# A change to a kernel

A Trainium2 kernel in Tile for eight cores. Each change is traced through the code before it is run; then its result is given, and at the end why.

## The inputs

From the reference program:

~~~python
D_MODEL = 1024
BATCH = 1
SEQ = 1024
DEPTH = 1
GRID_W = 64
CTX_LEN = 256
MIX_W = D_MODEL
F_GROUPS = 4
F_DIM = D_MODEL // 8
FOURIER_W = F_GROUPS * F_DIM
GDN_HEADS = 4
GDN_DK = D_MODEL // 8
GDN_DV = D_MODEL // 8
QK_W = GDN_HEADS * GDN_DK
V_W = GDN_HEADS * GDN_DV
IN_W = FOURIER_W + 2 * QK_W + 2 * V_W + 4 * GDN_HEADS
SHORT_CONV = 3
CHUNK = 64
D_FF = ((8 * D_MODEL // 3 + 127) // 128) * 128
EPS = 1e-6
kernel_name = "hybrid_fourier_gdn_convglu_dit"
_drawn_inputs = setup_float32
def setup_float32(seed: int = 0) -> dict:
    key = jax.random.key(0)
    ks = jax.random.split(key, 20)
    f32 = jnp.float32
    def nrm(k, shape, s):
        return jax.random.normal(k, shape, f32) * s
    L = DEPTH
    x = nrm(ks[0], (BATCH, SEQ, D_MODEL), 1.0)
    c = nrm(ks[1], (BATCH, D_MODEL), 1.0)
    ctx = nrm(ks[2], (BATCH, CTX_LEN, D_MODEL), 1.0)
    c_ctx = nrm(ks[3], (D_MODEL,), 1.0)
    w_ada = nrm(ks[4], (L, D_MODEL, 6 * D_MODEL), 0.5 * D_MODEL ** -0.5)
    b_ada = nrm(ks[5], (L, 6 * D_MODEL), 0.02)
    g_pre_mix = 1.0 + nrm(ks[6], (L, D_MODEL), 0.1)
    g_post_mix = 1.0 + nrm(ks[7], (L, D_MODEL), 0.1)
    g_pre_ffn = 1.0 + nrm(ks[8], (L, D_MODEL), 0.1)
    g_post_ffn = 1.0 + nrm(ks[9], (L, D_MODEL), 0.1)
    w_in = nrm(ks[10], (L, D_MODEL, IN_W), D_MODEL ** -0.5)
    w_qkv_conv = nrm(ks[11], (L, SHORT_CONV, 2 * QK_W + V_W), SHORT_CONV ** -0.5)
    a_log = jnp.log(jax.random.uniform(ks[12], (L, 2, GDN_HEADS), f32, minval=1.0, maxval=16.0))
    dt = jnp.exp(jax.random.uniform(ks[13], (L, 2, GDN_HEADS), f32,
                                    minval=math.log(1e-3), maxval=math.log(1e-1)))
    dt_bias = dt + jnp.log(-jnp.expm1(-dt))
    g_gdn = 1.0 + nrm(ks[14], (L, GDN_DV), 0.1)
    w_fourier = nrm(ks[15], (L, F_GROUPS, F_DIM, F_DIM), F_DIM ** -0.5)
    w_out = nrm(ks[16], (L, MIX_W, D_MODEL), MIX_W ** -0.5)
    w_up = nrm(ks[17], (L, D_MODEL, 2 * D_FF), D_MODEL ** -0.5)
    w_dwc = nrm(ks[18], (L, 3, 3, D_FF), 1.0 / 3.0)
    w_down = nrm(ks[19], (L, D_FF, D_MODEL), D_FF ** -0.5)
    return {"x": x, "c": c, "ctx": ctx, "c_ctx": c_ctx, "w_ada": w_ada, "b_ada": b_ada,
            "g_pre_mix": g_pre_mix, "g_post_mix": g_post_mix, "g_pre_ffn": g_pre_ffn,
            "g_post_ffn": g_post_ffn, "w_in": w_in, "w_qkv_conv": w_qkv_conv, "a_log": a_log,
            "dt_bias": dt_bias, "g_gdn": g_gdn, "w_fourier": w_fourier, "w_out": w_out,
            "w_up": w_up, "w_dwc": w_dwc, "w_down": w_down}
def setup_float32(seed=0):
    import zlib
    import numpy as np
    out = dict(_drawn_inputs(seed))
    spreads = {}
    factors = {'ctx': 19.384, 'c_ctx': 21.404, 'g_gdn': 2.798}
    for name, (base, spread) in spreads.items():
        noise = np.random.default_rng([zlib.crc32(name.encode()), seed]).standard_normal(out[name].shape)
        drawn = base * np.exp(spread * noise) if base else spread * noise
        out[name] = __import__('jax').numpy.asarray(drawn.astype(out[name].dtype))
    for name, factor in factors.items():
        out[name] = (out[name] * factor).astype(out[name].dtype)
    return out
def setup_inputs():
    return {k: jnp.asarray(v).astype(jnp.bfloat16) for k, v in setup_float32(0).items()}
~~~

## The kernel

This version passes the check below. Parts that the changes do not touch are left out, as marked.

~~~python
import numpy as np
import ml_dtypes
from concourse import mybir
import concourse.bass as bass
BF = mybir.dt.bfloat16
F32 = mybir.dt.float32
ACT = mybir.ActivationFunctionType
ALU = mybir.AluOpType
G = [list(range(8))]
NC = 10
CT = (128, 128, 96)
LEVELS = (2, 4, 8, 16, 32, 64)
def input_shard_spec():
    return {
        "a_log": (None, "hbm", ("core_a", "core_b")),
        "dt_bias": (None, "hbm", ("core_a", "core_b")),
        "w_dwc": (None, None, None, ("core_a", "core_b", "hbm")),
    }
def _bf(a):
    return np.ascontiguousarray(a.astype(np.float32).astype(ml_dtypes.bfloat16))
def _constants():
    i = np.arange(128)
# ... lines 23 to 52 left out
def kernel(tc, ins, outs):
# ... lines 54 to 65 left out
    mm = nc.tensor.matmul
    V, S, P = nc.vector, nc.scalar, nc.gpsimd
    ld = nc.sync.dma_start
    def T(pool, shape, dt=BF, name=None, tag="", bufs=None, offset=None):
        kw = {} if offset is None else {"offset": offset}
        return pool.tile(shape, dt, name=name, tag=tag or name, bufs=bufs, **kw)
    with tc.sbuf_pool(name="cp", bufs=1) as cp, tc.sbuf_pool(name="xp", bufs=1) as xp, \
            tc.sbuf_pool(name="hp", bufs=1) as hp, tc.sbuf_pool(name="wp", bufs=1) as wp, \
            tc.psum_pool(name="pp", bufs=8) as pp:
        def ps(name="ps"):
            return pp.tile([128, 512], F32, name=name, tag="ps")
# ... lines 77 to 80 left out
        mod2 = T(cp, [2, 256], BF, "mod2")
        mod2_all = T(cp, [2, 8, 256], BF, "mod2_all")
        u_my = T(cp, [128, 512], BF, "u_my")
        u_all = T(cp, [128, 8, 512], BF, "u_all")
# ... lines 85 to 92 left out
        rawr = [T(wp, [128, 8, 130], BF, f"rawr{t}", offset=30720 + 2080 * t) for t in range(3)]
        permt = T(cp, [128, 259], BF, "permt")
        perm, ident = permt[:, 0:128], permt[:, 128:256]
        cbf = T(cp, [128, cbf_np.shape[1]], BF, "cbf")
        cf = T(cp, [128, 256], F32, "cf")
# ... lines 98 to 110 left out
        with tc.collective(replica_groups=G, shared_outs=[t[:] for t in [mod1_all, modc_all, mod2_all, u_all, orecv, abr] + rawr + h2_all], sems=20) as cc:
            sems = list(cc.sems)
            def allgather(dst, src):
                sem = sems.pop()
                n = cc.remote_dma_broadcast_einops(dst, src, remote_sem=sem, repeat="R p f -> S p R f")
                cc.wait_inc(sem, n, acquire=[dst])
            def alltoall(dst, src):
                sem = sems.pop()
                n = cc.remote_dma_broadcast_einops(dst, src, remote_sem=sem, rearrange="R p S f -> S p R f")
                cc.wait_inc(sem, n, acquire=[dst])
# ... lines 121 to 125 left out
            ld(out=wada1[:], in_=ins["w_ada"][0][:, bass.ds(pid * 256, 256)].rearrange("(p k) n -> p k n", p=128))
            ld(out=permt[:], in_=perm_d[bass.ds(pid, 1)].rearrange("o p f -> (o p) f"))
            brow = T(cp, [24, 2, 128], BF, "brow")
            ld(out=brow[0:16, 0, :], in_=ins["b_ada"][0][0:2048].rearrange("(t p) -> t p", p=128))
# ... lines 130 to 146 left out
            ce = T(cp, [128, 2, 8], F32, "ce")
            c2 = T(cp, [128, 8, 2], BF, "c2")
            wq = T(wp, [128, 8, 3, 512], BF, "wq", offset=0)
            cst = T(cp, [128, 8, 256], BF, "cst")
            wf = T(cp, [128, 4, 128], BF, "wf")
            g8 = T(cp, [8, 256], BF, "g8")
            b2 = T(cp, [2, 256], BF, "b2")
            gg = T(cp, [128, 128], BF, "gg")
            dwr = T(cp, [9, 352], BF, "dwr")
            def more_loads(ts):
                for t in ts:
                    ld(out=wq[:, :, t, :], in_=w_in[0][:, 512 * (t + 1):512 * (t + 2)].rearrange("(k p) n -> p k n", p=128))
                if 0 in ts:
                    return
                ld(out=cf[:], in_=cf_d[:])
                ld(out=cbf[:], in_=cbf_d[:])
                ld(out=sel[0:32], in_=sel_d[:].rearrange("p (c t) -> p c t", c=10))
            def later_loads():
                ld(out=cst[:], in_=cs_d[bass.ds(pid, 1)].rearrange("o p (r n) -> (o p) r n", r=8))
                ld(out=wf[:], in_=ins["w_fourier"][0].rearrange("g m d -> m g d"))
                ld(out=brow[0:16, 1, :], in_=ins["b_ada"][0][3072:5120].rearrange("(t p) -> t p", p=128))
                ld(out=brow[16:24, 1, :], in_=ins["g_pre_ffn"][0].rearrange("(t p) -> t p", p=128))
                ld(out=g8[0:4, :], in_=ins["g_post_mix"][0].rearrange("(t n) -> t n", t=4))
                ld(out=g8[4:8, :], in_=ins["g_post_ffn"][0].rearrange("(t n) -> t n", t=4))
                ld(out=b2[:], in_=ins["b_ada"][0:1, bass.ds((pid // 4) * 2048 + pid * 256 + 2048, 256)].broadcast_to([2, 256]))
                ld(out=gg[:], in_=ins["g_gdn"][0:1, :].broadcast_to([128, 128]))
                ld(out=dwr[:], in_=ins["w_dwc"][0].rearrange("a b n -> (a b) n"))
                ld(out=wu[:], in_=w_in[0][:, 0:512].rearrange("(k p) n -> p k n", p=128))
                ld(out=wz[:], in_=w_in[0][:, 2048:2560].rearrange("(k p) n -> p k n", p=128))
            bcol = T(cp, [128, 2, 24], F32, "bcol")
            A1 = T(cp, [128, 8, 2], F32, "A1")
            B1 = T(cp, [128, 8, 2], F32, "B1")
            ss = T(cp, [128, 16], F32, "ss")
            rs = T(cp, [128, 16], F32, "rs")
            junk = T(cp, [128, 1024], BF, "junk")
            junk2 = T(cp, [128, 1024], BF, "junk2")
            hT = T(hp, [128, 8, 256], BF, "hT", offset=15360)
            hTo = T(cp, [128, 8, 130], BF, "hTo")
            hb = T(cp, [128, 8, 2], F32, "hb")
            wab = T(cp, [128, 8, 2], BF, "wab")
# ... lines 187 to 196 left out
            ET = T(wp, [128, NC, 256], BF, "ET", offset=43008)
            chunks = ((0, 256, 1), (256, 512, 259), (768, 512, 771))
            slot = [dd * (7 - 2 * i) + i for i in range(8)]
            def rstd(dst, src, n, w):
                p = dst.shape[0]
                V.tensor_scalar(dst, src, 1.0 / n, 1e-6, op0=ALU.mult, op1=ALU.add)
                P.tensor_tensor(dst, dst, mhalf[0:p].broadcast_to([p, w]), op=ALU.pow)
            def sumsq(src, col, act):
                p = src.shape[0]
                if act:
                    S.activation(junk[0:p], src, ACT.Square, accum_out=ss[0:p, col:col + 1])
                else:
                    V.scalar_tensor_tensor(junk2[0:p], src, 1.0, src, op0=ALU.mult, op1=ALU.mult, accum_out=ss[0:p, col:col + 1])
            def modulated(act, dst, src, kk, s):
                if act:
                    S.activation(dst, src, ACT.Identity, scale=A1[:, kk, s:s + 1], bias=B1[:, kk, s:s + 1])
                else:
                    V.tensor_scalar(dst, src, A1[:, kk, s:s + 1], B1[:, kk, s:s + 1], op0=ALU.mult, op1=ALU.add)
            ET_ = mybir.EngineType
            with tc.manual_schedule(engines={ET_.PE, ET_.Activation, ET_.DVE, ET_.SP}):
# ... lines 217 to 222 left out
                V.tensor_scalar(ce[:], ce[:], 0.5, 0.5, op0=ALU.mult, op1=ALU.add)
                V.tensor_tensor(c2[:].rearrange("p k s -> p s k"), c2r[:], ce[:], op=ALU.mult)
                for i in range(6):
                    V.memset(Xl[i][:], 0.0)
                pm = ps("pm")
                for j in range(2):
                    for k in range(8):
                        mm(pm[:, 2 * j:2 * j + 2], wada1[:, k, j * 128:(j + 1) * 128], c2[:, k, :], start=k == 0, stop=k == 7)
                V.tensor_copy(mod1[:], pm[:, 0:4])
                allgather(mod1_all[:], mod1[:])
                sumsq(xo[:], 10, True)
                S.copy(wq[0:1, 0, 1, 0:1], junk[0:1, 0:1])
                more_loads((1, 0))
                pb = ps("pb")
                mm(pb[:, 0:24], brow[:, 0, :], ident[0:24, 0:24], start=True, stop=True)
                V.tensor_copy(bcol[:, 0, :], pb[:, 0:24])
                def warm1(n):
                    pwm = ps("pwm")
                    for i in range(n):
                        mm(pwm[:, 0:128], onesb[:], onesb[:], start=True, stop=True)
                warm1(30)
                sumsq(xh[:], 11, False)
                sumsq(xt[0][:], 0, True)
                sumsq(xt[1][:], 1, True)
                rstd(rs[:, 10:11], ss[:, 10:11], 1024, 1)
                rstd(rs[0:2, 11:12], ss[0:2, 11:12], 1024, 1)
                Pdo = T(cp, [128, 128], BF, "Pd", bufs=3)
                V.tensor_scalar(Pdo[:], ident, rs[:, 10:11], None, op0=ALU.mult)
                dh = T(cp, [2, 2], BF, "dh")
                V.tensor_scalar(dh[:], ident[0:2, 0:2], rs[0:2, 11:12], None, op0=ALU.mult)
                pto = [ps(f"pto{q}") for q in range(4)]
                for kk in range(8):
# ... lines 255 to 258 left out
                m1v = mod1_all[:].rearrange("p r (j s) -> p (r j) s", s=2)
                bv = lambda a: bcol[:, 0, a:a + 8].unsqueeze(2).broadcast_to([128, 8, 2])
                V.tensor_tensor(A1[:], m1v[:, 8:16, :], bv(8), op=ALU.add)
                V.scalar_tensor_tensor(A1[:], A1[:], 1.0, bv(16), op0=ALU.add, op1=ALU.mult)
# ... lines 263 to 265 left out
                for kk in (0, 2, 1, 3, 4, 6, 5, 7):
                    modulated((kk // 2) % 2, hTo[:, kk, 1:129], pto[kk // 2][:, (kk % 2) * 128:(kk % 2 + 1) * 128], kk, 0)
                V.tensor_tensor(hb[:], ph.rearrange("p (k s) -> p k s", s=2), A1[:, :, 0:1].broadcast_to([128, 8, 2]), op=ALU.mult)
                V.tensor_tensor(hb[:], hb[:], B1[:, :, 0:1].broadcast_to([128, 8, 2]), op=ALU.add)
                V.tensor_tensor(hTo[:, :, 0:130:129], hb[:], permt[:, 257:259].unsqueeze(1).broadcast_to([128, 8, 2]), op=ALU.mult)
                pdc = []
                for c in range(2):
                    Pdc = T(cp, [128, 128], BF, "Pd", bufs=3)
                    V.tensor_scalar(Pdc[:], perm, rs[:, c:c + 1], None, op0=ALU.mult)
                    pdc.append(Pdc)
                pab = ps("pab")
                for k in range(8):
                    mm(pab[:, 0:16], hTo[:, k, 1:129], wab16[:, k, :], start=k == 0, stop=k == 7)
                V.tensor_copy(absend[:].rearrange("p (h d) t -> p t d h", d=2), pab[:, 0:16].rearrange("p (t d h) -> p t d h", t=2, d=2))
                alltoall(abr[:], absend[:])
# ... lines 281 to 295 left out
                def own(t):
                    for b in range(2):
                        pk = ps("pk")
                        for h in range(2):
                            for k in range(8):
                                mm(pk[:, 130 * h:130 * h + 130], wq[:, k, t, (2 * b + h) * 128:(2 * b + h + 1) * 128], hTo[:, k, :], start=k == 0, stop=k == 7)
                        dst = send[t][:, 4 * b:4 * b + 4, :].rearrange("p (h d) n -> p h d n", d=2)
                        srcv = pk[:, 0:260].rearrange("p (h n) -> p h n", h=2)
                        for d in range(2):
                            (S.copy if b else V.tensor_copy)(dst[:, :, d, :], srcv[:, :, ::-1] if d else srcv)
                    alltoall(rawr[t][:], send[t][:])
# ... lines 307 to 315 left out
                V.tensor_copy(y[:, 0, :], abv[:, 0, :])
                V.tensor_scalar(y[:, 1, :], abv[:, 1, :], bias[:, 1:2], None, op0=ALU.add)
                ya = T(cp, [128, 2, NC], F32, "ya")
                S.activation(ya[:, 1, :], y[:, 1, :], ACT.Abs)
# ... lines 320 to 343 left out
                for t in (1, 0, 2):
                    for j in range(3):
                        V.tensor_scalar(cdg[:, 3 * t + j, :], ident, cwf[:, t, j:j + 1], None, op0=ALU.mult)
                own(2)
                prw = ps("prw")
# ... lines 349 to 351 left out
                cj = T(cp, [128, NC], F32, "cj")
                V.tensor_scalar(cj[:], gcc, -1.0, None, op0=ALU.mult)
                ex = T(cp, [128, 3, NC], F32, "ex")
                V.tensor_copy(ex[:, 0, :], gcc)
                V.tensor_tensor(ex[:, 1, :], gl, gcc, op=ALU.subtract)
                V.tensor_copy(ex[:, 2, :], gl)
                S.activation(ex[:], ex[:], ACT.Exp)
                V.tensor_scalar(ex[:, 0, :], ex[:, 0, :], -1.0, None, op0=ALU.mult)
                def context(t):
                    pr = ps("pr")
                    for k in range(8):
                        mm(pr[:, 0:256], wq[:, k, t, bass.ds(hh * 128, 128)], hT[:, k, :], start=k == 0, stop=k == 7)
                    S.copy(rawp[:, t, 1:257], pr[:, 0:256])
                context(1)
                context(2)
                wu = T(wp, [128, 8, 512], BF, "wu", offset=0)
                wz = T(wp, [128, 8, 512], BF, "wz", offset=8192)
                V.tensor_copy(cst[0:1, 0, 0:1], gv[0:1, 0:1])
                later_loads()
            eqT = T(xp, [128, NC, 128], BF, "eqT", offset=16384)
            def decays(c):
                q0 = 0 if c >= 2 else 128
                pe = ps("pe")
                mm(pe[:, q0:384 - q0], sel[:, c, :], Rr[:].unsqueeze(1).broadcast_to([128, 3 - q0 // 64, 128]), start=True, stop=False)
                mm(pe[:, q0:256], ident, maskadd[:, q0:256], start=False, stop=True)
                S.activation(ET[:, c, q0:256], pe[:, q0:256], ACT.Exp, bias=cj[:, c:c + 1])
                if c >= 2:
                    S.activation(eqT[:, c, :], pe[:, 256:384], ACT.Exp)
# ... lines 380 to 384 left out
            sq = T(cp, [128, NC, 2, 128], BF, "sq")
            def silu2(dst, src, tag, view=lambda a: a):
                th = T(cp, [128, 512], F32, "th", tag=tag)
                n = src.shape[-1]
                S.activation(th[:, 0:n], src, ACT.Tanh, scale=0.5)
                V.scalar_tensor_tensor(dst, view(th[:, 0:n]), 1.0, view(src), op0=ALU.add, op1=ALU.mult)
            def conv(ci):
                t0, n, r0 = chunks[ci]
                c0, c1 = t0 // 128, (t0 + n) // 128
                for t in (1, 0, 2) if ci else (1, 2):
# ... lines 395 to 404 left out
                    dst = vT[:, c0:c1, :] if t == 2 else kq[:, c0:c1, t, :]
                    silu2(dst, pc[:, 0:n], ("junk", "junk2")[(t + ci) % 2], lambda a: a.rearrange("p (c t) -> p c t", t=128))
                    if t == (0 if ci else 1):
                        w0 = 0 if ci else 1
                        V.tensor_tensor(sq[:, c0:c1, w0:2], kq[:, c0:c1, w0:2], kq[:, c0:c1, w0:2], op=ALU.mult)
            def norms(ci):
# ... lines 411 to 423 left out
                V.tensor_tensor(kd[:, c0:c1], ex[:, 1, c0:c1], cb[:, c0:c1], op=ALU.mult)
                P.tensor_tensor(prt[:, c0:c1, w0:2], sse[:, c0:c1, w0:2], expo[:, w0:2].unsqueeze(1).broadcast_to([128, c1 - c0, 2 - w0]), op=ALU.pow)
            for _ in conv(0):
                pass
# ... lines 428 to 439 left out
            def front():
                for _ in conv(2):
                    yield
                yield
                norms(2)
                yield
                for c in range(6, NC):
                    decays(c)
                    yield
            GA = T(cp, [128, NC, 3, 128], BF, "GA")
            F = T(cp, [128, NC, 2, 128], BF, "F")
            QD = T(cp, [128, NC, 128], BF, "QD")
            UWs = []
            def UW():
                if not UWs:
                    UWs.append(T(cp, [128, NC, 2, 128], BF, "UW", tag="sq"))
                return UWs[0]
            MT = T(hp, [128, NC, 128], BF, "MT", offset=15360)
            RT = T(hp, [128, NC, 128], BF, "RT", offset=17920)
            TT = T(cp, [128, NC, 128], BF, "TT")
            Tm = T(cp, [128, NC, 128], BF, "Tm")
            def prep(c):
# ... lines 462 to 466 left out
                if c >= 2:
                    P.tensor_tensor(QD[:, c, :], kq[:, c, 0, :], eqT[:, c, :], op=ALU.mult)
                pkt = ps("pkt")
                pkb = pkt[:].bitcast(BF)
# ... lines 471 to 476 left out
                else:
                    V.tensor_scalar(F[:, c, 1, :], pkb[:, 0:128], ex[:, 0, c:c + 1], None, op0=ALU.mult)
            state, ready, done = [None], set(), [0]
            def scan(c):
                Sp = state[0]
                if c < NC - 1:
                    pst = ps("pst")
                    mm(pst[:, 0:128], GA[:, c, 0, :], UW()[:, c, 0, :], start=True, stop=c == 0)
                    if c:
                        mm(pst[:, 0:128], MT[:, c, :], Sp[:], start=False, stop=True)
                    Sn = T(cp, [128, 128], BF, "Sn", bufs=3)
                    V.tensor_copy(Sn[:], pst[:, 0:128])
                    state[0] = Sn
                if c >= 2:
                    po = ps("po")
                    mm(po[:, 0:128], GA[:, c, 1, :], UW()[:, c, 0, :], start=True, stop=False)
                    mm(po[:, 0:128], RT[:, c, :], Sp[:], start=False, stop=True)
                    i = c - 2
                    S.activation(osend[:, bass.ds(dd * (7 - 2 * i) + i, 1), :], po[:, 0:128].unsqueeze(1), ACT.Copy, scale=prt[:, c, 0:1])
            def batch(b0, nb, add):
                v3 = lambda t: t[:, b0:b0 + nb, :]
                bcm = lambda m: m.unsqueeze(1).broadcast_to([128, nb, 128])
                half = lambda t, s, h: v3(t).rearrange("p c (b o s) -> p c b o s", o=2, s=s)[:, :, :, h, :]
                one = lambda t, c, s, h: t[:, b0 + c, :].rearrange("p (b o s) -> p b o s", o=2, s=s)[:, :, h, :]
# ... lines 501 to 512 left out
                for lv, s in enumerate(LEVELS):
                    X = Xl[lv]
                    px = ps("px")
                    pv4 = lambda t: t[:, 0:nb * 64].rearrange("p (c b s) -> p c b s", c=nb, s=s)
                    for c in range(nb):
                        mm(px[:, c * 64:(c + 1) * 64], GA[:, b0 + c, 2, :], one(Tm, c, s, 0), start=True, stop=True)
                    V.tensor_tensor(half(X, s, 0), pv4(px), lvm[lv].rearrange("p (b s) -> p b s", s=s).unsqueeze(1).broadcast_to([128, nb, 64 // s, s]), op=ALU.mult)
                    yield
                    if lv < 5:
                        pd = ps("pd")
                        for c in range(nb):
                            mm(pd[:, c * 64:(c + 1) * 64], TT[:, b0 + c, :], one(X, c, s, 0), start=True, stop=False)
                            mm(pd[:, c * 64:(c + 1) * 64], ident, one(Tm, c, s, 0), start=False, stop=True)
                        S.copy(half(Tm, s, 0), pv4(pd))
                    pdt = ps("pdt")
                    for c in range(nb):
                        mm(pdt[:, c * 64:(c + 1) * 64], X[:, b0 + c, :], one(TT, c, s, 1), start=True, stop=add)
                        if not add:
                            mm(pdt[:, c * 64:(c + 1) * 64], ident, one(TT, c, s, 1), start=False, stop=True)
                    if add:
                        V.tensor_tensor(half(TT, s, 1), pv4(pdt), half(TT, s, 1), op=ALU.add)
                    else:
                        S.copy(half(TT, s, 1), pv4(pdt))
                    yield
                def uw(c, w, act):
                    puw = ps("puw")
                    for e in range(w):
                        mm(puw[:, 256 * e:256 * e + 256], TT[:, c + e, :], F[:, c + e, :, :], start=True, stop=True)
                    dst, srcv = UW()[:, c:c + w, :, :], puw[:, 0:256 * w].rearrange("p (c a b) -> p c a b", c=w, a=2)
                    (S.copy if act else V.tensor_copy)(dst, srcv)
                def mr(c, w):
                    pw = ps("pw")
                    n = 2 if c >= 2 else 1
                    for e in range(w):
                        mm(pw[:, 256 * e:256 * e + 128 * n], UW()[:, c + e, 1, :], GA[:, c + e, 0:n, :], start=True, stop=n == 1)
                        if n == 2:
                            mm(pw[:, 256 * e + 128:256 * e + 256], ident, QD[:, c + e, :], start=False, stop=True)
                    for e in range(w):
                        if c + e < NC - 1:
                            V.scalar_tensor_tensor(MT[:, c + e, :], ident, ex[:, 2, c + e:c + e + 1], pw[:, 256 * e:256 * e + 128], op0=ALU.mult, op1=ALU.add)
                    if n == 2:
                        S.copy(RT[:, c:c + w, :], pw[:, 0:256 * w].rearrange("p (c a b) -> p c a b", c=w, a=2)[:, :, 1, :])
                def go(c, w):
                    ready.update(range(c, c + w))
                    while done[0] in ready:
                        scan(done[0])
                        done[0] += 1
                if add:
                    uw(0, 2, False)
                    yield
                    uw(2, 2, True)
                    mr(0, 2)
                    yield
                    uw(4, 2, True)
                    mr(2, 2)
                    yield
                    go(0, 2)
                    yield
                    mr(4, 2)
                    yield
                    go(2, 2)
                    yield
                    go(4, 2)
                    yield
                else:
                    uw(6, 1, False)
                    uw(7, 1, True)
                    yield
                    mr(6, 1)
                    uw(8, 1, True)
                    yield
                    mr(7, 1)
                    go(6, 1)
                    yield
                    uw(9, 1, False)
                    mr(8, 1)
                    go(7, 1)
                    yield
                    mr(9, 1)
                    go(8, 1)
                    yield
                    go(9, 1)
            yTf = T(cp, [128, 4, 128], BF, "yTf")
            yTd = T(cp, [128, 4, 128], BF, "yTd")
            bc = T(cp, [128, 2, 1024], BF, "bc")
            A2 = T(cp, [128, 8], F32, "A2")
            B2 = T(cp, [128, 8], F32, "B2")
            zs = T(cp, [128, 512], BF, "zs")
            wadac = T(cp, [128, 8, 256], BF, "wadac", tag="wada1")
            wout = T(xp, [128, 8, 1024], BF, "wout", offset=0)
            wup = T(cp, [128, 2, 8, 352], BF, "wup")
            def gate_z():
                pz = ps("pz")
                for k in range(8):
                    mm(pz[:], hTo[:, k, 1:129], wz[:, k, :], start=k == 0, stop=k == 7)
                    if k % 2 and k < 7:
                        yield
                V.tensor_scalar(gg[:], gg[:], 0.5, None, op0=ALU.mult)
                silu2(zs[:], pz[:], "junk")
                P.tensor_tensor(zs[:].rearrange("p (h e) -> p h e", h=4), zs[:].rearrange("p (h e) -> p h e", h=4), gg[:].unsqueeze(1).broadcast_to([128, 4, 128]), op=ALU.mult)
                yield
            def fourier(gis):
                AB = AB_[0]
                for gi in gis:
                    pl = ps("pl")
                    for r in range(8):
                        mm(pl[:, 0:256], u_all[:, r, gi * 128:(gi + 1) * 128], cst[:, r, :], start=r == 0, stop=r == 7)
                        if r == 3:
                            yield
                    cl = T(cp, [128, 256], BF, "cl", bufs=2)
                    S.copy(cl[:], pl[:, 0:256])
                    yield
                    py = ps("py")
                    mm(py[:, 0:128], AB[:, 0, gi * 128:(gi + 1) * 128], cl[:, 0:128], start=True, stop=False)
                    mm(py[:, 0:128], AB[:, 1, gi * 128:(gi + 1) * 128], cl[:, 128:256], start=False, stop=True)
                    V.tensor_copy(yTf[:, gi, :], py[:, 0:128])
                    yield
            AB_, wadar = [], []
            def filler():
                pu = ps("pu")
                for k in range(8):
                    mm(pu[:], hTo[:, k, 1:129], wu[:, k, :], start=k == 0, stop=k == 7)
                    if k == 3:
                        yield
                S.copy(u_my[:], pu[:])
                allgather(u_all[:], u_my[:])
                V.tensor_copy(wadac[0:1, 0, 0:1], u_my[0:1, 0:1])
                V.tensor_copy(wout[0:1, :, 0:1], u_my[0:1, 0:8].unsqueeze(2))
                V.tensor_copy(wup[0:1, :, 0, 0:1], u_my[0:1, 0:2].unsqueeze(2))
                ld(out=wadac[:], in_=ins["w_ada"][0][:, bass.ds(pid * 256 + 3072, 256)].rearrange("(p k) n -> p k n", p=128))
                for k in range(8):
                    ld(out=wout[:, k, :], in_=ins["w_out"][0][k * 128:(k + 1) * 128, :])
                for t in (1, 0):
                    ld(out=wup[:, t], in_=ins["w_up"][0][:, bass.ds(pid * 352 + 2816 * t, 352)].rearrange("(k p) n -> p k n", p=128))
                yield
                for _ in gate_z():
                    yield
                AB = T(cp, [128, 2, 512], BF, "AB", tag="junk2")
                AB_.append(AB)
                for t, tab in ((0, ccos), (1, csin)):
                    pf = ps("pf")
                    mm(pf[:], tab, wf[:].rearrange("m g d -> m (g d)"), start=True, stop=True)
                    S.copy(AB[:, t, :], pf[:])
                    yield
                for _ in fourier((0,)):
                    yield
                pmc = ps("pmc")
                for j in range(2):
                    for k in range(8):
                        mm(pmc[:, j:j + 1], wadac[:, k, j * 128:(j + 1) * 128], c2[:, k, 0:1], start=k == 0, stop=k == 7)
                V.tensor_copy(modc[:], pmc[:, 0:2])
                allgather(modc_all[:], modc[:])
                wadar.append(T(cp, [128, 8, 256], BF, "wadar", tag="wada1"))
                ld(out=wadar[0][:], in_=ins["w_ada"][0][:, bass.ds((pid // 4) * 2048 + pid * 256 + 2048, 256)].rearrange("(p k) n -> p k n", p=128))
                for j in (0, 2):
                    V.tensor_copy(wdn()[0:2, 4:8, j, 0:1], modc[0:2, 0:1].unsqueeze(2).broadcast_to([2, 4, 1]))
                down_loads(range(4, 8))
                yield
                pb2 = ps("pb2")
                mm(pb2[:, 0:24], brow[:, 1, :], ident[0:24, 0:24], start=True, stop=True)
                V.tensor_copy(bcol[:, 1, :], pb2[:, 0:24])
                yield
                for _ in fourier((1, 2, 3)):
                    yield
            wd = ins["w_down"][0].rearrange("(r n) m -> n r m", r=8)
            wdn_ = []
            def wdn():
                if not wdn_:
                    wdn_.append(T(wp, [128, 8, 3, 1024], BF, "wdn", offset=0))
                return wdn_[0]
            def down_loads(rs_):
                for r in rs_:
                    ld(out=wdn()[:, r, 0:2, :], in_=wd[0:256, r].rearrange("(c p) m -> p c m", p=128))
                    ld(out=wdn()[0:96, r, 2, :], in_=wd[256:352, r])
            gens = {"a": batch(0, 6, True), "w": front(), "b": batch(6, 4, False), "f": filler()}
            order = "aawawawawa" + "awwwwffa" + "babfabfabfabfabfabf" + "abfabf" * 20
            for key in order:
                next(gens[key], None)
            for _ in gens["b"]:
                pass
            alltoall(orecv[:], osend[:])
            pm2 = ps("pm2")
            for k in range(8):
                mm(pm2[0:2, 0:256], c2[:, k, 0:1].broadcast_to([128, 2]), wadar[0][:, k, :], start=k == 0, stop=k == 7)
            m2 = T(cp, [2, 256], F32, "m2")
            V.tensor_tensor(m2[:], pm2[0:2, 0:256], b2[:], op=ALU.add)
            pgt = ps("pgt")
            mm(pgt[0:2, 0:256], permt[0:8, 256:257].broadcast_to([8, 2]), g8[:], start=True, stop=True)
            V.tensor_tensor(mod2[:], m2[:], pgt[0:2, 0:256], op=ALU.mult)
            allgather(mod2_all[:], mod2[:])
            mcv = modc_all[:].rearrange("p r j -> p (r j)")
            V.tensor_tensor(B2[:], mcv[:, 0:8], bcol[:, 1, 0:8], op=ALU.add)
            V.tensor_tensor(A2[:], mcv[:, 8:16], bcol[:, 1, 8:16], op=ALU.add)
            V.scalar_tensor_tensor(A2[:], A2[:], 1.0, bcol[:, 1, 16:24], op0=ALU.add, op1=ALU.mult)
            G1, G2 = bc[:, 0, :], bc[:, 1, :]
            ov = orecv[:].rearrange("p (h d) e -> p h d e", d=2)
            oss = T(cp, [128, 8], F32, "oss")
            junk = T(cp, [128, 1024], BF, "junkb", tag="junk")
            junk2 = T(cp, [128, 1024], BF, "junk2b", tag="Tm")
            osb = T(cp, [128, 512], BF, "osb", tag="u_my")
            x2 = T(cp, [128, 1024], F32, "x2", tag="kq")
            x2b = T(cp, [128, 1024], BF, "x2b", tag="junk2")
            yg = T(cp, [128, 1024], F32, "yg", tag="F")
            st = T(cp, [128, 16], F32, "st")
            sp = T(cp, [128, 16], F32, "sp")
            quarter = [slice(256 * q, 256 * q + 256) for q in range(4)]
            half = [slice(0, 512), slice(512, 1024)]
            hd = [slice(h * 128, (h + 1) * 128) for h in range(4)]
            dwc = T(cp, [128, 3, 9], F32, "dwc")
            PT = 6
            dwd = T(cp, [128, PT, 128], BF, "dwd", tag="vT")
            gp = [T(hp, [128, 18, 66], BF, f"gp{ct}", offset=2560 * ct) for ct in range(3)]
            val = [T(hp, [128, 2, 512], BF, f"val{ct}", offset=7680 + 2560 * ct) for ct in range(3)]
            asend = [T(xp, [128, 8, 128], BF, f"asend{ct}", offset=16384 + 2048 * ct) if ct < 2 else T(cp, [128, 8, 128], BF, "asend2", tag="hTo") for ct in range(3)]
            cacc = [T(hp, [128, 2, 512], F32, "cacc0", offset=15360), T(cp, [128, 2, 512], F32, "cacc1", tag="sq"), T(cp, [128, 2, 512], F32, "cacc2", tag="GA")]
            with tc.manual_schedule(engines={ET_.PE, ET_.Activation, ET_.DVE}):
                def gains(r):
                    pbc = ps("pbc")
                    mm(pbc[:], onesb[0:1, :], mod2_all[0:1, 2 * r:2 * r + 2, :], start=True, stop=True)
                    return pbc
                def keep_gain(r, pbc):
                    S.copy(bc[:, r // 2, (r % 2) * 512:(r % 2 + 1) * 512], pbc[:])
                def warm(n):
                    pwm = ps("pwm")
                    for i in range(n):
                        mm(pwm[:], ident, cst[:, 0:2, :], start=True, stop=True)
                warm(7)
                po2 = [ps("po2"), ps("po2")]
                for g in range(2):
                    mm(po2[g][:, 0:256], ident, ov[:, 2 * g:2 * g + 2, 0, :], start=True, stop=False)
                    mm(po2[g][:, 0:256], anti, ov[:, 2 * g:2 * g + 2, 1, :], start=False, stop=True)
                pys = [ps(f"py{q}") for q in range(4)]
                for q in range(4):
                    for k in range(4):
                        mm(pys[q][:, 0:256], yTf[:, k, :], wout[:, k, quarter[q]], start=k == 0, stop=False)
                warm(1)
                pbc = [gains(r) for r in range(2)]
                for h in range(2):
                    src = po2[0][:, hd[h]]
                    S.activation(junk[:, hd[h]], src, ACT.Square, accum_out=oss[:, h:h + 1])
                ob = yg[:, 0:256]
                V.tensor_copy(ob, po2[1][:, 0:256])
                for h in range(2):
                    src = ob[:, hd[h]]
                    V.scalar_tensor_tensor(junk2[:, hd[h]], src, 1.0, src, op0=ALU.mult, op1=ALU.mult, accum_out=oss[:, 2 + h:3 + h])
                rstd(oss[:, 4:8], oss[:, 0:4], 128, 4)
                for g in range(2):
                    V.tensor_tensor(osb[:, 256 * g:256 * g + 256], (po2[0][:, 0:256], ob)[g], zs[:, 256 * g:256 * g + 256], op=ALU.mult)
                pot = [ps("pot"), ps("pot")]
                Pos = [T(cp, [128, 128], BF, f"Po{h}", tag="Po", bufs=4) for h in range(4)]
                for h in range(4):
                    if h % 2 == 0:
                        V.tensor_scalar(Pos[h][:], ident, oss[:, 4 + h:5 + h], None, op0=ALU.mult)
                    else:
                        S.activation(Pos[h][:], ident, ACT.Copy, scale=oss[:, 4 + h:5 + h])
                for h in range(4):
                    mm(pot[h // 2][:, hd[h % 2]], osb[:, hd[h]], Pos[h][:], start=True, stop=True)
                S.copy(yTd[:, 0:2, :], pot[0][:, 0:256].rearrange("p (h t) -> p h t", h=2))
                V.tensor_copy(yTd[:, 2:4, :], pot[1][:, 0:256].rearrange("p (h t) -> p h t", h=2))
                def scaled(parts, gain, col):
                    for i, (src, sl) in enumerate(parts):
                        sc = st[:, col + 1 + i % 2:col + 2 + i % 2]
                        S.activation(junk[:, sl], src, ACT.Square, accum_out=sc)
                        V.tensor_tensor(yg[:, sl], src, gain[:, sl], op=ALU.mult)
                        if i:
                            V.scalar_tensor_tensor(st[:, col:col + 1], sc, 1.0 / 1024, st[:, col:col + 1], op0=ALU.mult, op1=ALU.add)
                        else:
                            V.tensor_scalar(st[:, col:col + 1], sc, 1.0 / 1024, 1e-6, op0=ALU.mult, op1=ALU.add)
                        if i == len(parts) - 1:
                            P.tensor_tensor(st[:, col:col + 1], st[:, col:col + 1], mhalf, op=ALU.pow)
                        yield
                for r in range(2):
                    keep_gain(r, pbc[r])
                for q in range(4):
                    for k in range(4):
                        mm(pys[q][:, 0:256], yTd[:, k, :], wout[:, 4 + k, quarter[q]], start=False, stop=k == 3)
                warm(8)
                V.tensor_scalar(st[:, 15:16], ss[:, 10:11], 1.0 / 1024, 1e-6, op0=ALU.mult, op1=ALU.add)
                def square(q):
                    S.activation(junk[:, quarter[q]], pys[q][:, 0:256], ACT.Square, accum_out=sp[:, 8 + q:9 + q])
                def square_yg(q):
                    S.activation(junk[:, quarter[q]], yg[:, quarter[q]], ACT.Square, accum_out=sp[:, q:q + 1])
                def gain_yg(q):
                    V.tensor_tensor(yg[:, quarter[q]], pys[q][:, 0:256], G1[:, quarter[q]], op=ALU.mult)
                def cross(q):
                    V.scalar_tensor_tensor(junk2[:, quarter[q]], yg[:, quarter[q]], 2.0 / 1024, xo[:, quarter[q]], op0=ALU.mult, op1=ALU.mult, accum_out=sp[:, 4 + q:5 + q])
# ... lines 799 to 817 left out
                V.reduce_sum(st[:, 12:13], sp[:, 0:4], axis=mybir.AxisListType.X)
                V.tensor_scalar(st[:, 12:13], st[:, 12:13], 1.0 / 1024, None, op0=ALU.mult)
                V.scalar_tensor_tensor(st[:, 3:4], st[:, 12:13], st[:, 0:1], st[:, 13:14], op0=ALU.mult, op1=ALU.add)
                V.scalar_tensor_tensor(st[:, 3:4], st[:, 3:4], st[:, 0:1], st[:, 15:16], op0=ALU.mult, op1=ALU.add)
                V.tensor_scalar(st[:, 3:4], st[:, 3:4], 1e-6, None, op0=ALU.max)
                P.tensor_tensor(st[:, 3:4], st[:, 3:4], mhalf, op=ALU.pow)
                for n in range(2):
# ... lines 825 to 828 left out
                for kk in range(8):
                    mm(pts[kk // 2][:, (kk % 2) * 128:(kk % 2 + 1) * 128], x2b[:, kk * 128:(kk + 1) * 128], Pd2[:], start=True, stop=True)
                warm(5)
                for kk in (0, 2, 1, 3, 4, 6, 5, 7):
                    hf, k = kk // 4, kk % 4
# ... lines 834 to 838 left out
                    if k % 2:
                        allgather(h2_all[hf][:, k // 2], h2[hf][:, k - 1:k + 1, :].rearrange("p k t -> p (k t)"))
                for r in (2, 3):
                    keep_gain(r, gains(r))
                S.activation(sm[:, 2:3], h2[1][:, 3, 0:1], ACT.Silu)
                for j in (0, 2):
                    V.tensor_copy(wdn()[0:1, 0:4, j, 0:1], h2[1][0:1, 3, 0:4].unsqueeze(2))
                down_loads(range(4))
                for ct in range(3):
# ... lines 848 to 852 left out
                P.memset(asend[2][96:128], 0.0)
                warm(2)
                for k in range(PT):
                    V.tensor_scalar(dwd[0:CT[2], k, 0:CT[2]], ident[0:CT[2], 0:CT[2]], dwc[0:CT[2], 2, k:k + 1], None, op0=ALU.mult)
                for n in range(2):
                    V.scalar_tensor_tensor(x2[:, half[n]], yg[:, half[n]], st[:, 0:1], xo[:, half[n]], op0=ALU.mult, op1=ALU.add)
# ... lines 859 to 861 left out
                    def part(t, qs):
                        for q in qs:
                            for hf in range(2):
                                for k in range(2):
                                    kk = 2 * q + k
                                    mm(banks[1 - t][hf][0:n, :], wup[:, t, kk, ct * 128:ct * 128 + n], h2_all[q // 2][:, q % 2, 4 * hf:4 * hf + 4, k * 128:(k + 1) * 128], start=kk == 0, stop=kk == 7)
# ... lines 868 to 877 left out
                def keep_val(ct, banks):
                    for hf in range(2):
                        S.copy(val[ct][0:CT[ct], hf, :], banks[hf][0:CT[ct], :])
                def view(t):
                    return t.rearrange("p (r w) -> p r w", w=64)
                def win(ct, hf, k):
                    return gp[ct][0:CT[ct], 8 * hf + k // 3:8 * hf + k // 3 + 8, k % 3:k % 3 + 64]
                def scale_tap(dst, ct, hf, k):
                    S.activation(view(dst), win(ct, hf, k), ACT.Copy, scale=dwc[0:CT[ct], ct, k:k + 1])
                def taps(ct, ks, first=None):
                    n = CT[ct]
                    for k in ks:
                        for hf in range(2):
                            acc = cacc[ct][0:n, hf, :]
                            V.scalar_tensor_tensor(view(acc), win(ct, hf, k), dwc[0:n, ct, k:k + 1], view(first[hf][0:n, :] if first else acc), op0=ALU.mult, op1=ALU.add)
                        first = None
                def pool_tap(ct, hf, k, old, slot):
                    n = CT[ct]
                    tmp = T(xp, [128, 512], F32, f"tmp{ct}{k}{hf}", offset=2048 * slot)
                    scale_tap(tmp[0:n, :], ct, hf, k)
                    P.tensor_tensor(cacc[ct][0:n, hf, :], old, tmp[0:n, :], op=ALU.add)
                def gate(ct, between=None):
                    n = CT[ct]
                    sgs = []
                    for hf in range(2):
                        sg = T(cp, [128, 512], BF, "sg", tag=("QD", "Tm")[hf])
                        S.activation(sg[0:n, :], cacc[ct][0:n, hf, :], ACT.Silu)
                        sgs.append(sg)
                    if between:
                        between()
                    for hf in range(2):
                        V.tensor_tensor(asend[ct][0:n, 4 * hf:4 * hf + 4, :], sgs[hf][0:n, :].rearrange("p (s t) -> p s t", s=4), val[ct][0:n, hf, :].rearrange("p (s t) -> p s t", s=4), op=ALU.mult)
                    alltoall(arecv[ct], asend[ct][:])
                accs = [ps(f"acc{i}") for i in range(3)]
                cols = [half[0], quarter[2], quarter[3]]
                def down(ct):
                    n = CT[ct]
                    for m in range(3):
                        w = cols[m].stop - cols[m].start
                        for r in range(8):
                            mm(accs[m][:, 0:w], arecv[ct][0:n, r, :], wdn()[0:n, r, ct, cols[m]], start=ct == 0 and r == 0, stop=ct == 2 and r == 7)
                nine = list(range(9))
                vb = up(0)
# ... lines 921 to 943 left out
                gate(2)
                warm(3)
                down(2)
                xout = T(cp, [128, 4, 256], BF, "xout", tag="osend")
                for _ in scaled([(accs[m][:, 0:cols[m].stop - cols[m].start], cols[m]) for m in range(3)], G2, 8):
                    pass
                for q in range(4):
                    qs = slice(256 * q, 256 * q + 256)
                    V.scalar_tensor_tensor(xout[:, q, :], yg[:, qs], st[:, 8:9], x2[:, qs], op0=ALU.mult, op1=ALU.add)
                    xall = h2_all[q // 2][:, q % 2]
                    allgather(xall, xout[:, q, :])
                    ld(out=out[0][:, qs].rearrange("(r p) f -> p r f", p=128), in_=xall)
~~~

## The check

Each version is built for the chip and then run in the instruction-level simulator with its race detector on. The run must end, and the outputs must be finite and agree with the reference within bounds. A version can fail by a data race, a semaphore race, a deadlock, NaN or inf, wrong values, a read of memory that it has not written, or a refusal by the build. The simulator fills memory that was never written with NaN and refuses most reads of bytes that still belong to an earlier tile. Tile gives a tile its slot at its first write; tiles of one tag take their slots in the order in which the code first writes them, while other ready work may be reordered; a deadlock over slots is found when the kernel is built.

## Change 1, to the kernel above

~~~diff
--- before.py
+++ after.py
@@ -575,22 +575,15 @@
                     go(4, 2)
                     yield
                 else:
-                    uw(6, 1, False)
-                    uw(7, 1, True)
-                    yield
-                    mr(6, 1)
-                    uw(8, 1, True)
-                    yield
-                    mr(7, 1)
-                    go(6, 1)
-                    yield
-                    uw(9, 1, False)
-                    mr(8, 1)
-                    go(7, 1)
-                    yield
-                    mr(9, 1)
-                    go(8, 1)
-                    yield
+                    for c in range(6, NC):
+                        uw(c, 1, c % 2)
+                    yield
+                    for c in range(6, NC):
+                        mr(c, 1)
+                    yield
+                    for c in range(6, NC - 1):
+                        go(c, 1)
+                        yield
                     go(9, 1)
             yTf = T(cp, [128, 4, 128], BF, "yTf")
             yTd = T(cp, [128, 4, 128], BF, "yTd")
@@ -601,16 +594,6 @@
             wadac = T(cp, [128, 8, 256], BF, "wadac", tag="wada1")
             wout = T(xp, [128, 8, 1024], BF, "wout", offset=0)
             wup = T(cp, [128, 2, 8, 352], BF, "wup")
-            def gate_z():
-                pz = ps("pz")
-                for k in range(8):
-                    mm(pz[:], hTo[:, k, 1:129], wz[:, k, :], start=k == 0, stop=k == 7)
-                    if k % 2 and k < 7:
-                        yield
-                V.tensor_scalar(gg[:], gg[:], 0.5, None, op0=ALU.mult)
-                silu2(zs[:], pz[:], "junk")
-                P.tensor_tensor(zs[:].rearrange("p (h e) -> p h e", h=4), zs[:].rearrange("p (h e) -> p h e", h=4), gg[:].unsqueeze(1).broadcast_to([128, 4, 128]), op=ALU.mult)
-                yield
             def fourier(gis):
                 AB = AB_[0]
                 for gi in gis:
@@ -645,8 +628,6 @@
                 for t in (1, 0):
                     ld(out=wup[:, t], in_=ins["w_up"][0][:, bass.ds(pid * 352 + 2816 * t, 352)].rearrange("(k p) n -> p k n", p=128))
                 yield
-                for _ in gate_z():
-                    yield
                 AB = T(cp, [128, 2, 512], BF, "AB", tag="junk2")
                 AB_.append(AB)
                 for t, tab in ((0, ccos), (1, csin)):
@@ -685,21 +666,12 @@
                     ld(out=wdn()[:, r, 0:2, :], in_=wd[0:256, r].rearrange("(c p) m -> p c m", p=128))
                     ld(out=wdn()[0:96, r, 2, :], in_=wd[256:352, r])
             gens = {"a": batch(0, 6, True), "w": front(), "b": batch(6, 4, False), "f": filler()}
-            order = "aawawawawa" + "awwwwffa" + "babfabfabfabfabfabf" + "abfabf" * 20
+            order = "aawaawaawfaw" + "wwwwfa" + "babfabfabfabfabfabf" + "abfabf" * 20
             for key in order:
                 next(gens[key], None)
             for _ in gens["b"]:
                 pass
             alltoall(orecv[:], osend[:])
-            pm2 = ps("pm2")
-            for k in range(8):
-                mm(pm2[0:2, 0:256], c2[:, k, 0:1].broadcast_to([128, 2]), wadar[0][:, k, :], start=k == 0, stop=k == 7)
-            m2 = T(cp, [2, 256], F32, "m2")
-            V.tensor_tensor(m2[:], pm2[0:2, 0:256], b2[:], op=ALU.add)
-            pgt = ps("pgt")
-            mm(pgt[0:2, 0:256], permt[0:8, 256:257].broadcast_to([8, 2]), g8[:], start=True, stop=True)
-            V.tensor_tensor(mod2[:], m2[:], pgt[0:2, 0:256], op=ALU.mult)
-            allgather(mod2_all[:], mod2[:])
             mcv = modc_all[:].rearrange("p r j -> p (r j)")
             V.tensor_tensor(B2[:], mcv[:, 0:8], bcol[:, 1, 0:8], op=ALU.add)
             V.tensor_tensor(A2[:], mcv[:, 8:16], bcol[:, 1, 8:16], op=ALU.add)
@@ -736,7 +708,22 @@
                     pwm = ps("pwm")
                     for i in range(n):
                         mm(pwm[:], ident, cst[:, 0:2, :], start=True, stop=True)
-                warm(7)
+                pm2 = ps("pm2")
+                for k in range(8):
+                    mm(pm2[0:2, 0:256], c2[:, k, 0:1].broadcast_to([128, 2]), wadar[0][:, k, :], start=k == 0, stop=k == 7)
+                m2 = T(cp, [2, 256], F32, "m2")
+                V.tensor_tensor(m2[:], pm2[0:2, 0:256], b2[:], op=ALU.add)
+                pgt = ps("pgt")
+                mm(pgt[0:2, 0:256], permt[0:8, 256:257].broadcast_to([8, 2]), g8[:], start=True, stop=True)
+                V.tensor_tensor(mod2[:], m2[:], pgt[0:2, 0:256], op=ALU.mult)
+                allgather(mod2_all[:], mod2[:])
+                pz = ps("pz")
+                for k in range(8):
+                    mm(pz[:], hTo[:, k, 1:129], wz[:, k, :], start=k == 0, stop=k == 7)
+                silu2(zs[:], pz[:], "QD")
+                zv = zs[:].rearrange("p (h e) -> p h e", h=4)
+                V.scalar_tensor_tensor(zv, zv, 0.5, gg[:].unsqueeze(1).broadcast_to([128, 4, 128]), op0=ALU.mult, op1=ALU.mult)
+                warm(2)
                 po2 = [ps("po2"), ps("po2")]
                 for g in range(2):
                     mm(po2[g][:, 0:256], ident, ov[:, 2 * g:2 * g + 2, 0, :], start=True, stop=False)
~~~

### Trace

1. Hunks in the diff's order.
 - `batch`, else branch: `uw` for chunks 6 to 9, then a yield, `mr` for 6 to 9, a yield, then `go` one per yield. It touches UW (tag "sq"), MT, RT and banks of tag "ps".
 - `gate_z` is deleted, along with its call in `filler`. It read hTo, wz and gg, used a th tile of tag "junk", and wrote zs.
 - `order` is altered: one "f" now lies between "a" and "w".
 - The pm2/pgt/mod2 block leaves the unscheduled region.
 - It reappears at the head of the second `tc.manual_schedule`, followed by the pz block (hTo, wz, th of tag "QD", zs through DVE). `warm(7)` becomes `warm(2)`.

2. `batch`. Does a scan meet its operands? For c=6, `uw(6, 1, 0)` uses VectorE and writes UW[6]; `uw(7, 1, 1)` uses ScalarE; 8 and 9 repeat this. `mr(6,1)` reads UW[6], QD[6] and GA[6], then writes MT[6] and RT[6]. `mr(9,1)` skips MT because `c + e < NC - 1` is false, and `scan(9)` skips MT by the same test. `go(6,1)` adds 6 to `ready` and scans only if `done[0]` is 6, so chunk order survives any interleaving; `go(9,1)` is last. Each `puw` or `pw` is evacuated at once. All operands are written earlier in the code. Closed.

3. `order`. The old prefix "aawawawawa"+"awwwwffa" gives 8 a, 8 w and 2 f. The new "aawaawaawfaw"+"wwwwfa" gives 8 a, 8 w and 2 f. Can UW take tag "sq" before `norms(2)` is traced? UW first appears after six levels with two yields each, twelve in all, so eight "a" steps do not reach it. `pu` now stays open over "awwwww": one bank of eight is held while other work uses the rest. How many banks conv takes is partly left out. The third f, now the AB step, still follows all eight w, so AB's tag "junk2" comes after the same conv steps as in the old order. No fault shows here.

4. Tag "QD". QD is 10*128*2 = 2560 bytes and th is 512*4 = 2048, so it fits. QD's last read is in `mr(9,1)`, traced before th. The next tile is sg in `gate`, first written after zs is formed. Tag "junk" loses one tile; junkb follows the conv tiles. Closed.

5. Arithmetic. Previously gg was multiplied by 0.5 and GpSimd multiplied zs by it. Now `V.scalar_tensor_tensor(zv, zv, 0.5, gg..., op0=ALU.mult, op1=ALU.mult)` gives zs*0.5*gg. The factor 0.5 is exact in bf16 short of underflow. The operands are all SBUF, start at partition 0, and lie on VectorE; in0 and out coincide element by element. In `silu2` VectorE takes one PSUM input, `src`, and th from SBUF, so the limit the Trainium skill gives under PSUM, one PSUM tensor input, is kept. zs is next read by VectorE for osb, later in code. Values are right.

6. mod2. The number and order of `sems.pop()` calls are unchanged: modc, then orecv, then mod2. `gains(r)` reads mod2_all after the allgather with its acquire. wadar's load is traced in `filler`; c2 is computed earlier, and b2 and g8 are loaded earlier. Does the manual order stall? PE issues pm2, pgt, pz, pwm, po2 twice, pys four times. VectorE issues m2, mod2, the silu2 op and zv before any later release, so the banks return. No cycle arises from this block itself.

7. hTo. The block reads `hTo[:, k, 1:129]`. The tile asend2 shares tag "hTo" but is first written by `P.memset(asend[2][96:128], 0.0)`, traced after pz. The read is first, so hTo stays live for it.

8. wz. Is it still in place at the new read? Its tile is `T(wp, [128, 8, 512], BF, "wz", offset=8192)`: 8*512*2 = 8192 bytes, hence wp bytes 8192 to 16383. The tile `T(wp, [128, 8, 3, 1024], BF, "wdn", offset=0)` is 8*3*1024*2 = 49152 bytes, bytes 0 to 49151, and contains all of wz.

9. When is wdn first written? In `filler`, after modc: `V.tensor_copy(wdn()[0:2, 4:8, j, 0:1], modc...)` for j = 0 and 2, then `down_loads(range(4, 8))`. Rows r=4 to 7 lie at 24576 to 49151, which do not touch wz's bytes, but the slot belongs to the whole tile and is taken at this first write. With one f for `pu` part one, one for part two, two for pf, fourier((0,)) and then modc, this falls within the first dozen f steps. The string holds 2 + 6 + 40 = 48, so `filler` is traced to its end before the final `alltoall(orecv...)`.

10. In the old code `gate_z` ran in `filler` before that write, so wz's last reader preceded wdn. Now the last reader, `mm(pz[:], hTo[:, k, 1:129], wz[:, k, :], ...)` for k = 0 to 7, is traced after it, within the second manual block. Thus wdn's first write needs wz's release, wz's release needs all eight pz matmuls, and those belong to a block that fixes the order of PE, Activation and DVE.

11. Could the write be put off until after pz? The pz matmuls have no data edge from wdn: they need hTo, wz and a bank. The blocked copy itself is VectorE work outside the block, traced before it. If ready work may pass the copy and PE may enter the block while VectorE still has that copy pending, the cycle opens: pm2, pgt and pz run, wz is released, and the copy follows. If the block's fixed order begins only after earlier work on its engines, the copy waits for pz and pz waits for the copy. Nothing in the printed lines lets the block overtake it, and program order demands wdn before wz's last read.

12. Would it instead be stale bytes? The slot is withheld until the old tile is released, so wdn does not overwrite wz silently. NaN and wrong values are therefore less likely than a stalled allocation.

13. Weighing. Steps 2 to 7 leave values, banks, semaphores and tags sound. The fault met first is in steps 8 to 11: wdn must claim bytes 0 to 49151 while wz, at 8192 to 16383, still has readers traced later in an ordered block. The forecast is a slot deadlock found at build, with passing as the alternative if the scheduler can carry the pz matmuls past the pending copy.

Verdict before the run: it deadlocks (chance of passing: 27 in 100).

### Result

The version passed the check.

## Why change 1 passed

A near version was refused by the build:

~~~text
ValueError: Not enough space for pool "wp" with 48 kb per partition, max_allocated=0 in MemoryType.SB. There was 46.125 kb per partition left
Pool allocated at kernel.py:84
~~~

From that version to this one:

~~~diff
--- before.py
+++ after.py
@@ -721,5 +721,5 @@
                 for k in range(8):
                     mm(pz[:], hTo[:, k, 1:129], wz[:, k, :], start=k == 0, stop=k == 7)
-                silu2(zs[:], pz[:], "th")
+                silu2(zs[:], pz[:], "QD")
                 zv = zs[:].rearrange("p (h e) -> p h e", h=4)
                 V.scalar_tensor_tensor(zv, zv, 0.5, gg[:].unsqueeze(1).broadcast_to([128, 4, 128]), op0=ALU.mult, op1=ALU.mult)
~~~

The tightest place is SBUF space, and `silu2(zs[:], pz[:], "QD")` holds it. The `th` tile inside `silu2` is `[128, 512]` F32, 2048 bytes per partition. Tag "QD" already holds `QD`, 10 × 128 × 2 = 2560 bytes, so the slot does not grow.

The near version gave that tile the tag "th". The message says that "wp" needs 48 KiB and 46.125 KiB was left, 1.875 KiB short. Without the 2 KiB slot, 48.125 KiB would remain: 0.125 KiB spare. The 48 KiB matches `wdn`, 8 × 3 × 1024 × 2 = 49152 bytes. Two rules are at work: the tiles of one tag share slots sized to the largest of them, and, as the message shows, a pool must fit in the space that is left. The slot is also free in time: the last printed reads of `QD` are in `mr`, and `sg` comes after.

The other risk is the moved read of `wz`, bytes 8192 to 16383 of "wp". The early writes of `wdn` take only rows 4 to 7, from 4 × 6144 = 24576. Rows 0 to 3 are written by `down_loads(range(4))`, later in code than the `pz` matmuls. The first write of `wdn` still waits for the last use of `wz`, which is the `pz` matmuls. Those matmuls take nothing from `wdn`, and the pass shows that this wait closed no cycle.

On a chip. No chip run of this version is shown, and a pass in the simulator leaves that open.

The trace in hindsight. Steps 9 and 10 hold: the first write of `wdn` needs the release of `wz`, and that needs the `pz` matmuls. Step 11 went wrong with "program order demands wdn before wz's last read": Tile makes the first write of `wdn` wait for that read, although the read is traced later. Step 11 had also noted that "The pz matmuls have no data edge from wdn" and had named the way through, in which `pz` runs, `wz` is released and the copy follows. The pass shows that the pending copy did not block the `pz` matmuls.

Step 4 had the right sizes, 2560 and 2048, but did not say that the reuse decides whether "wp" still fits. Step 6's statement that no cycle arises inside the block stands.

To carry over. When a read moves past the first write of an overlapping fixed-offset tile, that write waits for the read; check whether the read in turn needs anything that waits for the write before predicting a slot deadlock. When a temporary moves, check whether its tag already has a slot at least as large and no longer read.
